# A change to a kernel

A Trainium2 kernel in Tile. Each change is traced through the code before it is run; then its result is given, and at the end why.

## The inputs

From the reference program:

~~~python
D_MODEL = 1024
BATCH = 1
SEQ = 2048
DEPTH = 1
HEAD_DIM = 64
ATT_WIDTH = D_MODEL // 2
N_ATT_HEADS = ATT_WIDTH // HEAD_DIM
DIL_PATTERNS = ((128, 1), (512, 4), (2048, 16))
POOL_WIDTH = D_MODEL - ATT_WIDTH
POOL_WINDOWS = (2, 4, 8, 16)
N_POOL_GROUPS = len(POOL_WINDOWS)
POOL_GROUP_DIM = POOL_WIDTH // N_POOL_GROUPS
IN_WIDTH = 3 * ATT_WIDTH + POOL_WIDTH
MIX_WIDTH = ATT_WIDTH + POOL_WIDTH
D_FF = ((8 * D_MODEL // 3 + 127) // 128) * 128
CONV_WIDTH = 3
PLE_DIM = 256
EPS = 1e-6
kernel_name = "hybrid_dilated_attn_multiscale_pool_block"
_drawn_inputs = setup_inputs
def setup_inputs(seed: int = 0) -> dict:
    key = jax.random.key(seed)
    ks = jax.random.split(key, 20)
    f32 = jnp.float32
    def nrm(k, shape, scale):
        return jax.random.normal(k, shape, f32) * scale
    return {
        "x": nrm(ks[0], (BATCH, SEQ, D_MODEL), 1.0),
        "p": nrm(ks[1], (DEPTH, BATCH, SEQ, PLE_DIM), 1.0),
        "ln_mix": 1.0 + nrm(ks[2], (DEPTH, D_MODEL), 0.02),
        "w_in": nrm(ks[3], (DEPTH, D_MODEL, IN_WIDTH), D_MODEL ** -0.5),
        "pool_w": nrm(ks[4], (DEPTH, N_POOL_GROUPS, POOL_GROUP_DIM, POOL_GROUP_DIM), POOL_GROUP_DIM ** -0.5),
        "pool_scale": 1.0 + nrm(ks[5], (DEPTH, POOL_WIDTH), 0.1),
        "w_out": nrm(ks[6], (DEPTH, MIX_WIDTH, D_MODEL), MIX_WIDTH ** -0.5),
        "ln_ffn": 1.0 + nrm(ks[7], (DEPTH, D_MODEL), 0.02),
        "w_up": nrm(ks[8], (DEPTH, D_MODEL, 2 * D_FF), D_MODEL ** -0.5),
        "conv_w": nrm(ks[9], (DEPTH, CONV_WIDTH, 2 * D_FF), CONV_WIDTH ** -0.5),
        "conv_b": nrm(ks[10], (DEPTH, 2 * D_FF), 0.02),
        "w_down": nrm(ks[11], (DEPTH, D_FF, D_MODEL), D_FF ** -0.5),
        "ln_ple": 1.0 + nrm(ks[12], (DEPTH, D_MODEL), 0.02),
        "w_ple_gate": nrm(ks[13], (DEPTH, D_MODEL, D_MODEL), D_MODEL ** -0.5),
        "w_ple": nrm(ks[14], (DEPTH, PLE_DIM, D_MODEL), PLE_DIM ** -0.5),
        "ln_final": 1.0 + nrm(ks[15], (D_MODEL,), 0.02),
    }
def setup_inputs(seed=0):
    import zlib
    import numpy as np
    out = dict(_drawn_inputs(seed))
    spreads = {}
    factors = {'ln_mix': 4.524, 'ln_ffn': 4.694, 'conv_b': 4.798, 'ln_ple': 8.0, 'ln_final': 2.861}
    for name, (base, spread) in spreads.items():
        noise = np.random.default_rng([zlib.crc32(name.encode()), seed]).standard_normal(out[name].shape)
        drawn = base * np.exp(spread * noise) if base else spread * noise
        out[name] = __import__('jax').numpy.asarray(drawn.astype(out[name].dtype))
    for name, factor in factors.items():
        out[name] = (out[name] * factor).astype(out[name].dtype)
    return out
~~~

## The kernel

This version passes the check below. Parts that the changes do not touch are left out, as marked.

~~~python
import math
from contextlib import ExitStack
import concourse.bass as bass
import concourse.tile as tile
from concourse import mybir
from concourse.masks import make_identity
from concourse._compat import with_exitstack
F32 = mybir.dt.float32
F32R = mybir.dt.float32r
AF = mybir.ActivationFunctionType
ALU = mybir.AluOpType
PSUM = bass.MemoryType.PSUM
DRAM = bass.MemoryType.DRAM
P = 128
D = 1024
KD = D // P
S = 2048
H = 8
DH = 64
NPAIR = H // 2
FF = 2816
NF = FF // P
CH = 512
NCH = S // CH
NQ = S // P
PLE = 256
KP = PLE // P
# ... lines 28 to 31 left out
V_MIX, V_FFN, V_PLE, V_FIN = 0, 8, 16, 24
# ... lines 33 to 38 left out
def fp(ap):
    return ap.bitcast(F32)
def rdma(nc, dst, src):
    nc.sync.dma_start(fp(dst) if dst.dtype == F32R else dst, fp(src) if src.dtype == F32R else src)
# ... lines 43 to 45 left out
    def later(self, n, fn):
        self.todo.append([n, fn])
    def tick(self):
        due = []
        for e in self.todo:
            e[0] -= 1
            if e[0] <= 0:
                due.append(e)
        for e in due:
            self.todo.remove(e)
            e[1]()
    def flush(self):
        while self.todo:
            self.tick()
def split(nc, hi, lo, src, low=None):
    nc.scalar.copy(hi, src)
    (low or nc.gpsimd).tensor_tensor(lo, src, fp(hi), op=ALU.subtract)
def mm3(nc, ps, wh, wl, ah, al, first, last):
    nc.tensor.matmul(ps, wh, ah, start=first, stop=False)
    nc.tensor.matmul(ps, wh, al, start=False, stop=False)
    nc.tensor.matmul(ps, wl, ah, start=False, stop=last)
def rms_scale(nc, g, st, acc, n=CH):
    nj = n // P
    for j in range(nj):
        nc.tensor.matmul(st[:, j : j + 1], acc[:, j * P : (j + 1) * P], g.ones, start=True, stop=True)
    ms = g.tiny.tile([P, 4], F32, tag="ms", bufs=2, name="ms")
    nc.scalar.activation(ms[:, :nj], st[:, :nj], AF.Identity, bias=g.eps, scale=1.0 / D)
    pw = g.tiny.tile([P, 4], F32, tag="pw", bufs=8, name="pw")
    nc.gpsimd.tensor_tensor(pw[:, :nj], ms[:, :nj], g.mhalf[:, :nj], op=ALU.pow)
    return pw
def spread_prep(nc, g, pool, pw, n=CH):
    nj = n // P
    ph = g.tiny.tile([P, 4], F32R, tag="ph", bufs=2, name="ph")
    pl = g.tiny.tile([P, 4], F32, tag="pl", bufs=2, name="pl")
    nc.vector.tensor_copy(ph[:, :nj], pw[:, :nj])
    nc.vector.tensor_tensor(pl[:, :nj], pw[:, :nj], fp(ph[:, :nj]), op=ALU.subtract)
    dgs = []
    for part in (fp(ph), pl):
        dg = g.f32r_tile(pool).rearrange("p (a b) -> p a b", a=4)
        nc.vector.tensor_tensor(
            dg[:, :nj],
            g.ident[:, None, :].to_broadcast([P, nj, P]),
            part[:, :nj, None].to_broadcast([P, nj, P]),
            op=ALU.mult,
        )
        dgs.append(dg)
    return dgs
def spread(nc, pool, g, bc, dgs, n=CH):
    nj = n // P
    for i, dg in enumerate(dgs):
        nc.tensor.matmul(bc[:, :n], g.onesr, dg[:, :nj].rearrange("p a b -> p (a b)"), start=i == 0, stop=i == 1)
    if pool is None:
        return bc
    inv = pool.tile([P, CH], F32, tag="inv", bufs=1, name="inv")
    nc.scalar.copy(inv[:, :n], bc[:, :n])
    return inv
def add_square(nc, pool, acc, src, first, nsq=1):
# ... lines 103 to 109 left out
def normed(nc, g, hi, lo, src, inv, col, eng=None):
    gain = g.vec[:, col : col + 1]
    (eng or nc.vector).tensor_tensor(src, src, inv, op=ALU.mult)
    nc.scalar.activation(hi, src, AF.Copy, scale=gain)
    nc.vector.scalar_tensor_tensor(lo, src, gain, fp(hi), op0=ALU.mult, op1=ALU.subtract)
def phase_project(tc, g, xT, w_in, pool_w, rcnt):
    nc = tc.nc
    tk = g.ticker
    NZ, NV = 6, 3
    chunks = [(0, 256), (256, 256)] + [(t, CH) for t in range(CH, S, CH)]
    with ExitStack() as ctx:
        wres = ctx.enter_context(tc.tile_pool(name="a_w", bufs=1, reuse_waits="tile"))
        sb = ctx.enter_context(tc.tile_pool(name="a_sb", bufs=1, reuse_waits="tile"))
        psum = ctx.enter_context(tc.tile_pool(name="a_ps", bufs=6, space=PSUM, reuse_waits="tile"))
        psum1 = ctx.enter_context(tc.tile_pool(name="a_ps1", bufs=1, space=PSUM, reuse_waits="tile"))
        def small(name):
            return sb.tile([P, CH], F32, tag="raw", bufs=3, name=name)
# ... lines 127 to 129 left out
        def load_w(pool, grp, k, tag, bufs, low=None):
            raw = small(f"wr{grp}_{k}")
            nc.sync.dma_start(raw, w_in[k * P : (k + 1) * P, grp * 512 : (grp + 1) * 512])
            hi = pool.tile([P, 512], F32R, tag=tag + "h", bufs=bufs, name=f"wh{grp}_{k}")
            lo = pool.tile([P, 512], F32R, tag=tag + "l", bufs=bufs, name=f"wl{grp}_{k}")
            split(nc, hi, lo, raw, low)
            return hi, lo
# ... lines 137 to 140 left out
        held = {}
        def squares(c):
            t0, n = chunks[c]
            st = Shared()
            st.n, st.xs = n, []
            st.acc = sb.tile([P, CH], F32, tag="acc", name="acc")
# ... lines 147 to 152 left out
        def scale(st):
            pw = rms_scale(nc, g, psum1.tile([P, CH], F32, tag="st", name="st"), st.acc, st.n)
            st.dgs = spread_prep(nc, g, sb, pw, st.n)
        def spread_(st):
            st.inv = spread(nc, None, g, psum1.tile([P, CH], F32, tag="st", name="bc"), st.dgs, st.n)
            st.hn = []
        def norm_k(st, k):
            hi = sb.tile([P, CH], F32R, tag="hnh", bufs=KD, name=f"hnh{k}")
            lo = sb.tile([P, CH], F32R, tag="hnl", bufs=KD, name=f"hnl{k}")
# ... lines 162 to 169 left out
        raw = small("pw_raw")
# ... lines 171 to 173 left out
        for c, (t0, n) in enumerate(chunks):
            cs = slice(t0, t0 + n)
            final = c == len(chunks) - 1
            nxt = None
            for gi, grp in enumerate((0, 1, 2, 3) if not final else (0, 1, 3, 2)):
# ... lines 179 to 183 left out
                nt = 4 if grp != 2 else n // P
                ps = [psum.tile([P, CH], F32, tag="b1", name=f"z{c}_{grp}_{j}") for j in range(nt)]
                for k in range(KD):
                    low = nc.vector if n < CH and k % 2 else nc.gpsimd
# ... lines 188 to 193 left out
                    ah, al = cur.hn[k]
                    for j in range(nt):
                        js = slice(j * P, (j + 1) * P)
# ... lines 197 to 203 left out
                for j in range(nt):
                    pj = ps[j][:, :n]
                    if grp == 0:
                        hi, lo = zt("qh")[:, :n], zt("ql")[:, :n]
# ... lines 208 to 211 left out
                    elif grp == 1:
                        hi, lo = zt("kh")[:, :n], zt("kl")[:, :n]
# ... lines 214 to 227 left out
def pool_branch(nc, g, sb, psum, c, q, ps, t0, n, tail, rc, pw_h, pw_l, zt, final):
    HALO = 15
    w = WINDOWS[q]
    cs = slice(t0, t0 + n)
# ... lines 232 to 259 left out
    def finish(dh, dlo):
        py = psum.tile([P, CH], F32, tag="py", name="py")[:, :n]
        mm3(nc, py, pw_h[:, q, :], pw_l[:, q, :], dh, dlo, True, True)
        sc = g.vec[:, V_PS + q : V_PS + q + 1]
        hi, lo = zt("mh")[:, :n], zt("ml")[:, :n]
        nc.scalar.activation(hi, py, AF.Copy, scale=sc)
        nc.vector.scalar_tensor_tensor(lo, py, sc, fp(hi), op0=ALU.mult, op1=ALU.subtract)
        nc.gpsimd.dma_start(fp(g.mh[4 + q][:, cs]), fp(hi))
        nc.gpsimd.dma_start(fp(g.ml[4 + q][:, cs]), fp(lo))
    if q == 0:
        means()
    else:
        g.ticker.later(2 * q, means)
def phase_attention(tc, g, mx, near_b, far_b):
    nc = tc.nc
    NS = H * NQ
    with ExitStack() as ctx:
        sb = ctx.enter_context(tc.tile_pool(name="b_sb", bufs=1, reuse_waits="tile"))
        ps_s = ctx.enter_context(tc.tile_pool(name="b_s", bufs=1, space=PSUM, reuse_waits="tile"))
        ps_t = ctx.enter_context(tc.tile_pool(name="b_t", bufs=2, space=PSUM, reuse_waits="tile"))
        ps_o = ctx.enter_context(tc.tile_pool(name="b_o", bufs=1, space=PSUM, reuse_waits="tile"))
        heads, steps, groups, pairs = {}, {}, {}, {}
        def load_qk(h):
            t = heads[h] = Shared()
            pr, e = h // 2, h % 2
            rows = slice(DH * e, DH * e + DH)
            t.qhh = sb.tile([P, S], F32R, tag="qhh", bufs=2, name=f"qhh{h}")
            t.qll = sb.tile([P, S], F32R, tag="qll", bufs=2, name=f"qll{h}")
            t.ks = sb.tile([P, S], F32R, tag="ks", bufs=2, name=f"ks{h}")
            t.nb = sb.tile([P, 640], F32, tag="nb", bufs=2, name=f"nb{h}")
            t.fb = sb.tile([P, P], F32, tag="fb", bufs=2, name=f"fb{h}")
            for half in range(2):
                hs = slice(half * DH, half * DH + DH)
                rdma(nc, t.qhh[hs], g.qh[pr][rows, :])
                rdma(nc, t.ks[hs], (g.kh if half == 0 else g.kl)[pr][rows, :])
                rdma(nc, t.qll[hs], g.ql[pr][rows, :])
            nc.sync.dma_start(t.fb, far_b[h])
# ... lines 297 to 299 left out
            t.kr = t.ks.rearrange("p (i r) -> p r i", r=16)
        def load_v(h):
# ... lines 302 to 306 left out
            for q in range(4):
                v1 = sb.tile([P, 4, P], F32R, tag="v1", bufs=7, name=f"v1_{h}_{q}")
                v3 = sb.tile([P, 4, P], F32R, tag="v3", bufs=6, name=f"v3_{h}_{q}")
                rdma(nc, v1, near_v[:, 4 * q : 4 * q + 4, h, :])
                rdma(nc, v3, far_v[:, 4 * q : 4 * q + 4, h, :])
                t.v1.append(v1)
                t.v3.append(v3)
        def scores(s):
            h, n = divmod(s, NQ)
            if s % (2 * NQ) == 0:
                pt = pairs[h // 2] = Shared()
                pt.st1 = mx.tile([P, 2, 2, NQ], F32, tag="st1", bufs=2, name="st1")
                pt.st3 = mx.tile([P, 2, 2, 16], F32, tag="st3", bufs=2, name="st3")
                pt.s1 = mx.tile([P, S], F32, tag="s1", bufs=2, name="s1")
                pt.s3 = mx.tile([P, 16, P], F32, tag="s3", bufs=2, name="s3")
            t, pt, e = heads[h], pairs[h // 2], h % 2
# ... lines 323 to 332 left out
            qs = slice(n * P, (n + 1) * P)
            for qq, first in ((t.qhh, True), (t.qll, False)):
                for dst, c0, cw in parts:
                    nc.tensor.matmul(dst, qq[:, qs], t.ks[:, c0 : c0 + cw], start=first, stop=not first, skip_group_check=True)
# ... lines 337 to 342 left out
            nm1 = pt.st1[:, 0, e, n : n + 1]
            nm3 = pt.st3[:, 0, e, n : n + 1]
# ... lines 345 to 347 left out
            nc.vector.tensor_tensor_reduce(tt[:, 640:], fv, t.fb, 1.0, BIG, ALU.add, ALU.min, nm3)
            ee = sb.tile([P, 768], F32, tag="ee", bufs=2, name="ee")
            nc.scalar.activation(
                ee[:, 640 - w : 640], tt[:, 640 - w : 640], AF.Exp, bias=nm1, scale=-1.0, accum_out=pt.st1[:, 1, e, n : n + 1]
            )
            nc.scalar.activation(
                ee[:, 640:], tt[:, 640:], AF.Exp, bias=nm3, scale=-1.0, accum_out=pt.st3[:, 1, e, n : n + 1]
            )
            st = steps[s] = Shared()
            st.ee, st.nb = ee, nb
        def turn(s):
            st = steps[s]
            st.tp = ps_t.tile([P, 1024], F32, tag="t", name="tp")
            for b in range(5 - st.nb, 6):
                bs = slice(b * P, (b + 1) * P)
                nc.tensor.transpose(st.tp[:, bs], st.ee[:, bs], g.ident)
        def high(s):
            if s % 4 == 0:
                gr = groups[s // 4] = Shared()
                gr.h = sb.tile([P, 24, P], F32R, tag="pth", bufs=2, name="pth")
                gr.l = sb.tile([P, 24, P], F32R, tag="ptl", bufs=2, name="ptl")
            gr, st = groups[s // 4], steps[s]
            m = s % 4
            b0, b1 = 6 * m + 5 - st.nb, 6 * m + 6
            st.src = st.tp[:, (5 - st.nb) * P : 6 * P]
            st.dh = gr.h[:, b0:b1, :].rearrange("p a b -> p (a b)")
            st.dl = gr.l[:, b0:b1, :].rearrange("p a b -> p (a b)")
            nc.scalar.copy(st.dh, st.src)
        def low(s):
            st = steps.pop(s)
            nc.vector.tensor_tensor(st.dl, st.src, fp(st.dh), op=ALU.subtract)
        def near_pv(gi, kbs):
            gr, t, q0 = groups[gi], heads[gi // 4], 4 * (gi % 4)
            for kb in kbs:
# ... lines 382 to 387 left out
                for pt in (gr.h, gr.l):
                    nc.tensor.matmul(
                        gr.o1[:, lo_m * P : (hi_m + 1) * P],
                        t.v1[kt // 4][:, kt % 4, :],
                        pt[:, b0 : b1 + 1 : 5, :],
                        start=(kb == 0 and pt is gr.h),
                        stop=(last and pt is gr.l),
                        skip_group_check=True,
                    )
        def far_pv(gi, ms):
            gr, t = groups[gi], heads[gi // 4]
            for m in ms:
                dst = gr.o3[:, m * P : (m + 1) * P]
                vv = t.v3[gi % 4][:, m, :]
                nc.tensor.matmul(dst, vv, gr.h[:, 6 * m + 5, :], start=True, stop=False, skip_group_check=True)
                nc.tensor.matmul(dst, vv, gr.l[:, 6 * m + 5, :], start=False, stop=True, skip_group_check=True)
        def halves_sum(dst, o, e, copy, tail):
            ev = sb.tile([P, CH], F32, tag="ev", bufs=3, name="ev")
            copy(ev, o)
            ot = sb.tile([P, CH], F32, tag="ot", bufs=2, name="ot")
            mine = slice(DH * e, DH * e + DH)
            other = slice(DH * (1 - e), DH * (1 - e) + DH)
            (nc.scalar if tail else nc.sync).dma_start(ot[mine], ev[other])
            nc.gpsimd.tensor_tensor(dst, ev[mine], ot[mine], op=ALU.add)
        def values(gi, part):
            gr = groups[gi]
            h, q = divmod(gi, 4)
            pt, e = pairs[h // 2], h % 2
            mine = slice(DH * e, DH * e + DH)
            if part == 0:
                gr.o1 = ps_o.tile([P, CH], F32, tag="o1", name="o1")
                near_pv(gi, (0, -4))
            elif part == 1:
                gr.o3 = ps_o.tile([P, CH], F32, tag="o3", name="o3")
                near_pv(gi, (-1, -3))
                far_pv(gi, (0,))
            elif part == 2:
                near_pv(gi, (-2, 1))
                far_pv(gi, (1,))
# ... lines 427 to 439 stand in the diff
            for s in range(NS + 10):
                if s < NS:
                    h, n = divmod(s, NQ)
                    if n == 3 and h + 1 < H:
                        load_qk(h + 1)
                    if n == 14 and h + 1 < H:
                        load_v(h + 1)
                    scores(s)
                if 0 <= s - 1 < NS:
                    turn(s - 1)
                v = s - 6
                if 0 <= v < NS:
                    values(v // 4, v % 4)
                if 0 <= s - 1 < NS:
                    high(s - 1)
                if 0 <= s - 2 < NS:
                    low(s - 2)
                v = s - 10
                if 0 <= v < NS and v % 4 == 0:
                    values_end(v // 4)
                for pr in range(NPAIR):
                    base = (pr + 1) * 2 * NQ
                    if s == base + 2:
                        mix_stats(nc, g, mx, ps_o, pr, pairs[pr])
# ... lines 464 to 472 stand in the diff
    tp = psum.tile([P, CH], F32, tag="o3", name="tps")
# ... lines 474 to 482 stand in the diff
def mix_weights(nc, g, sb, pr, pt):
    sn, st3 = pt.sn, pt.st3
    def sm(name):
        return sb.tile([P, 2, 16], F32, tag=name, name=name)
    lo = sm("lo")
    nc.vector.tensor_tensor(lo, sn[:, 0], st3[:, 0], op=ALU.min)
    wts = sb.tile([P, 2, 2, 16], F32, tag="wts", name="wts")
    ex = sb.tile([P, 2, 2, 16], F32, tag="ex", name="ex")
    nc.gpsimd.tensor_tensor(ex[:, 0], lo, sn[:, 0], op=ALU.subtract)
    nc.gpsimd.tensor_tensor(ex[:, 1], lo, st3[:, 0], op=ALU.subtract)
    nc.scalar.activation(wts, ex, AF.Exp)
    d1, d3 = sm("d1"), sm("d3")
    nc.gpsimd.tensor_tensor(d1, wts[:, 0], sn[:, 1], op=ALU.mult)
    nc.gpsimd.tensor_tensor(d3, wts[:, 1], st3[:, 1], op=ALU.mult)
    nc.gpsimd.tensor_tensor(d1, d1, d3, op=ALU.add)
    rs = sm("rs")
# ... lines 499 to 505 stand in the diff
    cs = slice(c * CH, (c + 1) * CH)
    eng = nc.gpsimd if pr < NPAIR - 1 else nc.vector
    wb = []
    for a in range(2):
        w = sb.tile([P, CH], F32, tag=f"wb{a}", bufs=1, name=f"wb{a}")
        nc.sync.dma_start(
            w, g.wd[pr][2 * a : 2 * a + 2, None, cs].to_broadcast([2, DH, CH])
        )
        wb.append(w)
    m1 = sb.tile([P, CH], F32, tag="m1", bufs=1, name="m1")
    m3 = sb.tile([P, CH], F32, tag="m3", bufs=1, name="m3")
    eng.tensor_tensor(m1, pt.s1[:, cs], wb[0], op=ALU.mult)
    eng.tensor_tensor(
        m3.rearrange("p (i r) -> p i r", r=16),
        pt.s3.rearrange("p r i -> p i r")[:, c * 32 : c * 32 + 32, :],
        wb[1].rearrange("p (i r) -> p i r", r=16),
        op=ALU.mult,
    )
    eng.tensor_tensor(m1, m1, m3, op=ALU.add)
    pt.m1 = m1
def mix_store(nc, g, sb, pr, pt, c):
    cs = slice(c * CH, (c + 1) * CH)
    eng = nc.gpsimd if pr < NPAIR - 1 else nc.vector
    hi = sb.tile([P, CH], F32R, tag="ah", bufs=1, name="ah")
    lo = sb.tile([P, CH], F32R, tag="al", bufs=1, name="al")
    nc.vector.tensor_copy(hi, pt.m1)
    eng.tensor_tensor(lo, pt.m1, fp(hi), op=ALU.subtract)
    rdma(nc, g.mh[pr][:, cs], hi)
    rdma(nc, g.ml[pr][:, cs], lo)
# ... lines 535 to 541 stand in the diff
        psum = ctx.enter_context(tc.tile_pool(name="c_ps1", bufs=4, space=PSUM, reuse_waits="tile"))
        def bank(name):
            return psum.tile([P, CH], F32, tag="b1", name=name)
        def bank2(name):
            return ps2.tile([P, 1024], F32, tag="b2", name=name)
        def load_w(src, name, low=None):
            raw = sb.tile([P, 1024], F32, tag="raw", bufs=2, name="r" + name)
            nc.sync.dma_start(raw, src)
            hi = sb.tile([P, 1024], F32R, tag="wh", bufs=NW, name="h" + name)
            lo = sb.tile([P, 1024], F32R, tag="wl", bufs=NW, name="l" + name)
            split(nc, hi, lo, raw, low)
            return hi, lo
# ... lines 554 to 561 stand in the diff
        def new_acc():
            return sb.tile([P, CH], F32, tag="acc", bufs=2, name="acc")
        hn2 = {}
        rows = lambda w, k: w[k * P : (k + 1) * P, :]
        cctx = ExitStack()
        cb = cctx.enter_context(tc.tile_pool(name="c_c", bufs=1, reuse_waits="tile"))
        ks = [4, 5, 6, 7, 0, 1, 2, 3]
        wo = {}
        for i, k in enumerate(ks):
            low = nc.vector if i % 2 else nc.gpsimd
            wo[k] = load_w(rows(w_out, k), f"wo{k}", low) if i < NW else load_w2(cb, rows(w_out, k), f"wo{k}", low)
        hnp = None
        def hn_tiles(c, k):
            hi = hnp.tile([P, CH], F32R, tag="hnh", bufs=16, name=f"hnh{c}_{k}")
            lo = hnp.tile([P, CH], F32R, tag="hnl", bufs=16, name=f"hnl{c}_{k}")
            return hi, lo
        def load_mix(c, k):
            cs = slice(c * CH, (c + 1) * CH)
            mh = cb.tile([P, CH], F32R, tag="mh", bufs=8, name=f"mh{c}_{k}")
            ml = cb.tile([P, CH], F32R, tag="ml", bufs=8, name=f"ml{c}_{k}")
            rdma(nc, mh, g.mh[k][:, cs])
            rdma(nc, ml, g.ml[k][:, cs])
# ... lines 584 to 599 stand in the diff
            mix = {k: load_mix(c, k) for k in ks[:split_at]}
            acc = new_acc()
            hs, xs = [], []
            pss = []
            def part(grp, kk):
                for k in kk:
                    for j in range(4):
                        js = slice((4 * grp + j) * P, (4 * grp + j + 1) * P)
                        mm3(nc, pss[grp][j], wo[k][0][:, js], wo[k][1][:, js], *mix[k], k == ks[0], k == ks[-1])
                    tk.tick()
            def begin(grp):
                if grp == 0:
                    pss.append([bank(f"o{c}_{j}") for j in range(4)])
                else:
                    two = [bank2(f"o{c}_{4 + 2 * j}") for j in range(2)]
                    pss.append([two[j // 2][:, (j % 2) * CH : (j % 2 + 1) * CH] for j in range(4)])
                for j in range(4):
                    x = cb.tile([P, CH], F32, tag="xh1", bufs=10, name=f"xc{c}")
                    nc.sync.dma_start(x, xT[4 * grp + j, :, cs])
                    xs.append(x)
            def end(grp):
                for j in range(4):
                    jj = 4 * grp + j
                    nc.vector.tensor_tensor(xs[jj], pss[grp][j], xs[jj], op=ALU.add)
                    nc.scalar.dma_start(g.h1[jj][:, cs], xs[jj])
                    add_square(nc, sb, acc, xs[jj], jj == 0)
                    hs.append(xs[jj])
            if c == 0:
                for grp in range(2):
                    begin(grp)
                    part(grp, ks[:7])
                for cc in range(NCH):
                    mix_products(nc, g, mx, NPAIR - 1, last_pair, cc)
                    mix_store(nc, g, mx, NPAIR - 1, last_pair, cc)
                mxs.close()
                hnp = ctx.enter_context(tc.tile_pool(name="c_hn", bufs=1, side="right", reuse_waits="tile"))
                mix[ks[7]] = load_mix(c, ks[7])
                for grp in range(2):
                    part(grp, ks[7:])
                    end(grp)
            else:
                for grp in range(2):
                    begin(grp)
# ... lines 643 to 653 stand in the diff
            for gi, fs in enumerate(groups):
                order += [("u", half, wh * NF + f) for f in fs for wh in range(2)]
                if gi > 0:
                    order += [("d", half, f) for f in groups[gi - 1]]
            order += [("d", half, f) for f in groups[-1]]
        order += [("g", 0, k) for k in range(NW)]
        units, nload = {}, [0]
        def ahead(n):
            while nload[0] < min(n, len(order)):
                kind, half, i = key = order[nload[0]]
                src = {"u": lambda: w_up[i], "d": lambda: rows(w_down, i), "g": lambda: rows(w_gate, i)}[kind]()
                units[key] = load_w(src, f"{kind}{half}_{i}")
                nload[0] += 1
# ... lines 667 to 675 stand in the diff
            nc.scalar.activation(dst, ps, AF.Identity, bias=cb_, scale=cw[2])
# ... lines 677 to 685 stand in the diff
            pss = [bank2(f"up{half}_{f}_{w}") for w in range(2)]
            ws = [None, None]
            turns = [(w, c) for c in range(2) for w in range(2)] if first else [(w, c) for w in range(2) for c in range(2)]
            ys = []
            for w, c in turns:
                if ws[w] is None:
                    ws[w] = unit("u", half, w * NF + f)
                wh, wl = ws[w]
                for k in range(KD):
                    ksl = slice(k * P, (k + 1) * P)
                    mm3(nc, pss[w][:, c * CH : (c + 1) * CH], wh[:, ksl], wl[:, ksl], *hn2[2 * half + c, k], k == 0, k == KD - 1)
                tk.tick()
                if c == 1:
                    y = fb.tile([P, 1024], F32, tag="y", bufs=3, name="y")
                    conv(y, pss[w], w * NF + f, half)
# ... lines 701 to 708 stand in the diff
            wd = [unit("d", half, f) for f in fs]
            for c in range(2):
                for j in range(KD):
                    js = slice(j * P, (j + 1) * P)
                    ps = bank("dn")
                    for i in range(len(fs)):
                        a = [z[:, c * CH : (c + 1) * CH] for z in acts[i]]
                        mm3(nc, ps, wd[i][0][:, js], wd[i][1][:, js], *a, i == 0, i == len(fs) - 1)
                    nc.vector.tensor_tensor(hs[c][j], hs[c][j], ps, op=ALU.add)
                    if done:
# ... lines 719 to 726 stand in the diff
                tmp = fb.tile([P, CH], F32, tag="nt", bufs=2, name="nt")
                nc.scalar.dma_start(tmp, src[k][:, cs])
                normed(nc, g, *hn2[key, k], tmp, inv, col + k, nc.gpsimd)
        def chunk(c):
            return slice(c * CH, (c + 1) * CH)
        for half in range(2):
# ... lines 733 to 754 stand in the diff
                nc.scalar.dma_start(g.h2[j][:, chunk(2 * half + c)], hs[c][j])
# ... lines 756 to 787 stand in the diff
            for k in range(KP):
                raw = db.tile([P, CH], F32, tag="nt", bufs=3, name="praw")
                nc.sync.dma_start(raw, pT[k, :, cs])
                hi = db.tile([P, CH], F32R, tag="pph", bufs=2, name="pph")
                lo = db.tile([P, CH], F32R, tag="ppl", bufs=2, name="ppl")
                split(nc, hi, lo, raw)
# ... lines 794 to 822 stand in the diff
                    nc.vector.scalar_tensor_tensor(hs[j], hs[j], gain, inv, op0=ALU.mult, op1=ALU.mult)
                    nc.scalar.dma_start(outT[j, :, cs], hs[j])
            tk.later(1, one)
        tk.flush()
@with_exitstack
def tile_layer(ctx, tc, xT, pT, vec, w_in, pool_w, w_out, w_up, w_down, w_gate, w_ple, near_b, far_b, rcnt, outT, upto=9):
    nc = tc.nc
    g = Shared()
    cst = ctx.enter_context(tc.tile_pool(name="cst", bufs=1))
    dr = ctx.enter_context(tc.tile_pool(name="dr", bufs=1, space=DRAM))
    g.ident = cst.tile([P, P], F32, tag="ident", name="ident")
    make_identity(nc, g.ident)
    g.ones = cst.tile([P, 1], F32, tag="ones", name="ones")
    nc.gpsimd.memset(g.ones, 1.0)
    g.onesr = cst.tile([P, P], F32R, tag="onesr", name="onesr")
    nc.vector.tensor_copy(g.onesr, g.ones.to_broadcast([P, P]))
    g.tiny = ctx.enter_context(tc.tile_pool(name="tiny", bufs=1))
    g.pw = {}
# ... lines 841 to 848 left out
    g.qh = per(NPAIR, [P, S], F32R, "qh")
    g.ql = per(NPAIR, [P, S], F32R, "ql")
    g.kh = per(NPAIR, [P, S], F32R, "kh")
    g.kl = per(NPAIR, [P, S], F32R, "kl")
    g.vs = dr.tile([NQ, P, H, 2, DH], F32R, tag="vs", name="vs")
    g.mh = per(KD, [P, S], F32R, "mh")
    g.ml = per(KD, [P, S], F32R, "ml")
    g.std = per(NPAIR, [64, P], F32, "std")
    g.wd = per(NPAIR, [4, S], F32, "wd")
    g.h1 = per(KD, [P, S], F32, "h1")
    g.h2 = per(KD, [P, S], F32, "h2")
    g.ticker = Ticker()
    with tc.manual_schedule(engines={mybir.EngineType.PE}):
        phase_project(tc, g, xT, w_in, pool_w, rcnt)
        if upto > 1:
            mxs = ExitStack()
            mx = mxs.enter_context(tc.tile_pool(name="b_mx", bufs=1, side="right", reuse_waits="tile"))
            last = phase_attention(tc, g, mx, near_b, far_b)
            if upto > 2:
                phase_rest(tc, g, mxs, mx, last, xT, pT, w_out, w_up, w_down, w_gate, w_ple, outT)
            else:
                mxs.close()
    return g
_INS = ["xT", "pT", "vec", "w_in", "pool_w", "w_out", "w_up", "w_down", "w_gate", "w_ple", "near_b", "far_b", "rcnt"]
def _layout(i):
# ... lines 874 to 882 left out
    one = (dn >= 0) & (dn <= 128)
    two = (dn >= 0) & (dn <= 512) & (dn % 4 == 0)
    df = 16 * (qi - np.arange(P)[None])
    for h in range(H):
        sl = 2.0 ** (-8.0 * (h + 1) / H)
        b = sl * dn - np.where(one & two, math.log(2.0), 0.0)
        near[h] = np.where(one | two, b, BIG).astype(f)
# ... lines 890 to 892 left out
    return {
        "xT": c(np.asarray(i["x"])[0].T).reshape(KD, P, S),
        "pT": c(np.asarray(i["p"])[0, 0].T).reshape(KP, P, S),
# ... lines 896 to 902 left out
        "w_out": c(np.asarray(i["w_out"])[0]),
        "w_up": c(np.asarray(i["w_up"])[0].reshape(KD, P, 2 * NF, P).transpose(2, 1, 0, 3).reshape(2 * NF, P, D)),
        "w_down": c(np.asarray(i["w_down"])[0]),
        "w_gate": c(np.asarray(i["w_ple_gate"])[0]),
# ... lines 907 to 911 left out
def kernel(**inputs):
# ... lines 913 to 918 left out
    for name in _INS:
        a = laid[name]
        arrays[f"in_{name}_dram"] = a
        args.append(nc.dram_tensor(f"in_{name}_dram", a.shape, mybir.dt.from_np(a.dtype), kind="ExternalInput").ap())
    out = nc.dram_tensor("out_0_dram", (KD, P, S), F32, kind="ExternalOutput").ap()
# ... lines 924 to 927 left out
~~~

## The check

Each version is built for the chip and then run in the instruction-level simulator with its race detector on. The run must end, and the outputs must be finite and agree with the reference within bounds. A version can fail by a data race, a semaphore race, a deadlock, NaN or inf, wrong values, a read of memory that it has not written, or a refusal by the build. The simulator fills memory that was never written with NaN and refuses most reads of bytes that still belong to an earlier tile. Tile gives a tile its slot at its first write; tiles of one tag take their slots in the order in which the code first writes them, while other ready work may be reordered; a deadlock over slots is found when the kernel is built.

## Change 1, to the kernel above

~~~diff
--- before.py
+++ after.py
@@ -427,13 +427,13 @@
             else:
                 near_pv(gi, (2, 3))
                 far_pv(gi, (2, 3))
-                halves_sum(pt.s1[mine, q * CH : (q + 1) * CH], gr.o1, e, nc.scalar.copy, gi >= 30)
+                halves_sum(pt.s1[mine, q * CH : (q + 1) * CH], gr.o1, e, nc.scalar.copy, gi >= 29)
         def values_end(gi):
             gr = groups.pop(gi)
             h, q = divmod(gi, 4)
             pt, e = pairs[h // 2], h % 2
             mine = slice(DH * e, DH * e + DH)
-            halves_sum(pt.s3[mine, 4 * q : 4 * q + 4, :].rearrange("p r i -> p (r i)"), gr.o3, e, nc.vector.tensor_copy, gi >= 30)
+            halves_sum(pt.s3[mine, 4 * q : 4 * q + 4, :].rearrange("p r i -> p (r i)"), gr.o3, e, nc.vector.tensor_copy, gi >= 29)
         with tc.manual_schedule(engines={mybir.EngineType.PE, mybir.EngineType.DVE, mybir.EngineType.Activation}):
             load_qk(0)
             load_v(0)
@@ -464,9 +464,9 @@
                     if s == base + 8:
                         mix_weights(nc, g, mx, pr, pairs[pr])
                     for c in range(NCH):
-                        if s == base + 11 + 5 * c:
+                        if s == base + 11 + 4 * c:
                             mix_products(nc, g, mx, pr, pairs[pr], c)
-                        if s == base + 15 + 5 * c:
+                        if s == base + 14 + 4 * c:
                             mix_store(nc, g, mx, pr, pairs[pr], c)
     return pairs[NPAIR - 1]
 def mix_stats(nc, g, sb, psum, pr, pt):
@@ -474,9 +474,10 @@
     nc.tensor.transpose(tp[:64, :P], pt.st1.rearrange("p a e n -> p (a e n)"), g.ident)
     sx = sb.tile([64, P], F32, tag="sx", name="sx")
     nc.vector.tensor_copy(sx, tp[:64, :P])
-    nc.sync.dma_start(g.std[pr], sx)
+    q = nc.sync if pr < NPAIR - 1 else nc.gpsimd
+    q.dma_start(g.std[pr], sx)
     pt.sn = sb.tile([P, 2, 2, 16], F32, tag="sn", name="sn")
-    nc.sync.dma_start(
+    q.dma_start(
         pt.sn.rearrange("p a e r -> p (a e) r"),
         g.std[pr].rearrange("(ae n) q -> ae (n q)", n=NQ).rearrange("ae (i r) -> i ae r", r=16),
     )
@@ -499,7 +500,7 @@
     nc.vector.reciprocal(rs, d1)
     for a in range(2):
         nc.gpsimd.tensor_tensor(wts[:, a], wts[:, a], rs, op=ALU.mult)
-    nc.sync.dma_start(
+    (nc.sync if pr < NPAIR - 1 else nc.gpsimd).dma_start(
         g.wd[pr].rearrange("ae (i r) -> i ae r", r=16), wts.rearrange("p a e r -> p (a e) r")
     )
 def mix_products(nc, g, sb, pr, pt, c):
@@ -535,7 +536,7 @@
 def phase_rest(tc, g, mxs, mx, last_pair, xT, pT, w_out, w_up, w_down, w_gate, w_ple, outT):
     nc = tc.nc
     tk = g.ticker
-    NW = 6
+    NW = 5
     with ExitStack() as ctx:
         sb = ctx.enter_context(tc.tile_pool(name="c_sb", bufs=1, reuse_waits="tile"))
         ps2 = ctx.enter_context(tc.tile_pool(name="c_ps2", bufs=2, space=PSUM, reuse_waits="tile"))
@@ -554,8 +555,8 @@
         def load_w2(pool, src, name, low=None):
             raw = sb.tile([P, 1024], F32, tag="raw", bufs=2, name="r" + name)
             nc.sync.dma_start(raw, src)
-            hi = pool.tile([P, 1024], F32R, tag="xh", bufs=2, name="h" + name)
-            lo = pool.tile([P, 1024], F32R, tag="xl", bufs=2, name="l" + name)
+            hi = pool.tile([P, 1024], F32R, tag="xh", bufs=3, name="h" + name)
+            lo = pool.tile([P, 1024], F32R, tag="xl", bufs=3, name="l" + name)
             split(nc, hi, lo, raw, low)
             return hi, lo
         g.f32r_tile = lambda pool: pool.tile([P, CH], F32R, tag="dg", bufs=2, name="dg")
@@ -584,16 +585,16 @@
             return mh, ml
         def out_norm(c, acc, hs):
             def one():
-                g.pw[c] = rms_scale(nc, g, bank2("st"), acc)
+                g.pw[c] = rms_scale(nc, g, bank2("st") if c < 3 else bank("st"), acc)
                 if c < 2:
                     dgs = spread_prep(nc, g, sb, g.pw[c])
-                    tk.later(3, lambda: two(dgs))
+                    tk.later(2, lambda: two(dgs))
             def two(dgs):
                 inv = spread(nc, sb, g, bank2("bc"), dgs)
                 for k in range(KD):
                     hn2[c, k] = hn_tiles(c, k)
                     normed(nc, g, *hn2[c, k], hs[k], inv, V_FFN + k)
-            tk.later(2, one)
+            tk.later(4, one)
         for c in range(NCH):
             cs = slice(c * CH, (c + 1) * CH)
             split_at = 7 if c == 0 else 8
@@ -643,11 +644,9 @@
                     part(grp, ks)
                     end(grp)
             out_norm(c, acc, hs)
-        tk.flush()
         cctx.close()
         fctx = ExitStack()
         fb = fctx.enter_context(tc.tile_pool(name="c_f", bufs=1, reuse_waits="tile"))
-        halo = fb.tile([P, 2 * NF, 2], F32, tag="halo", name="halo")
         order = []
         groups = [(f, f + 1) for f in range(0, NF, 2)]
         for half in range(2):
@@ -667,9 +666,12 @@
         used = [0]
         def unit(*key):
             used[0] += 1
-            ahead(used[0] + 3)
+            ahead(used[0] + 2)
             return units.pop(key)
+        halo = []
         def conv(dst, ps, f, half):
+            if not halo:
+                halo.append(fb.tile([P, 2 * NF, 2], F32, tag="halo", name="halo"))
             cw = [g.vec[:, V_CW + 2 * NF * i + f : V_CW + 2 * NF * i + f + 1] for i in range(3)]
             cb_ = g.vec[:, V_CB + f : V_CB + f + 1]
             W = 1024
@@ -677,9 +679,9 @@
             nc.vector.scalar_tensor_tensor(dst[:, 1:], ps[:, : W - 1], cw[1], dst[:, 1:], op0=ALU.mult, op1=ALU.add)
             nc.vector.scalar_tensor_tensor(dst[:, 2:], ps[:, : W - 2], cw[0], dst[:, 2:], op0=ALU.mult, op1=ALU.add)
             if half == 0:
-                nc.vector.tensor_copy(halo[:, f, :], ps[:, W - 2 : W])
+                nc.vector.tensor_copy(halo[0][:, f, :], ps[:, W - 2 : W])
             else:
-                hl = halo[:, f, :]
+                hl = halo[0][:, f, :]
                 nc.vector.scalar_tensor_tensor(dst[:, 0:1], hl[:, 1:2], cw[1], dst[:, 0:1], op0=ALU.mult, op1=ALU.add)
                 nc.vector.scalar_tensor_tensor(dst[:, 0:2], hl, cw[0], dst[:, 0:2], op0=ALU.mult, op1=ALU.add)
         def up(f, half, first):
@@ -701,8 +703,8 @@
                     ys.append(y)
             nc.scalar.activation(ys[0], ys[0], AF.Silu)
             nc.vector.tensor_tensor(ys[0], ys[0], ys[1], op=ALU.mult)
-            ah = fb.tile([P, 1024], F32R, tag="ah", bufs=3, name="ah")
-            al = fb.tile([P, 1024], F32R, tag="al", bufs=3, name="al")
+            ah = fb.tile([P, 1024], F32R, tag="ah", bufs=4, name="ah")
+            al = fb.tile([P, 1024], F32R, tag="al", bufs=4, name="al")
             split(nc, ah, al, ys[0])
             return ah, al
         def down(fs, acts, hs, half, done=None):
@@ -719,8 +721,7 @@
                         done(c, j)
                     if j % 4 == 3:
                         tk.tick()
-        def renorm(pw, src, cs, key, col, n=CH):
-            dgs = spread_prep(nc, g, sb, pw, n)
+        def renorm(dgs, src, cs, key, col, n=CH):
             inv = spread(nc, sb, g, bank("bc"), dgs, n)
             for k in range(KD):
                 hn2[key, k] = hn_tiles(key, k)
@@ -733,22 +734,27 @@
             hs = [[], []]
             prev = None
             for gi, fs in enumerate(groups):
-                acts = [up(f, half, gi == 0 and f == 0) for f in fs]
+                final = gi == len(groups) - 1
+                acts = [up(fs[0], half, gi == 0)]
+                if final:
+                    dgs = spread_prep(nc, g, sb, g.pw[2 if half == 0 else 4])
+                acts.append(up(fs[1], half, False))
                 if gi == 0:
                     for c in range(2):
                         for j in range(KD):
                             ht = fb.tile([P, CH], F32, tag="h", bufs=16, name=f"h{half}_{c}_{j}")
                             nc.sync.dma_start(ht, g.h1[j][:, chunk(2 * half + c)])
                             hs[c].append(ht)
-                if gi == len(groups) - 1:
+                if final:
                     if half == 0:
-                        for c in range(2, 4):
-                            renorm(g.pw[c], g.h1, chunk(c), c, V_FFN)
+                        renorm(dgs, g.h1, chunk(2), 2, V_FFN)
                     else:
-                        renorm(g.pw[4], g.h2, chunk(0), 4, V_PLE)
+                        renorm(dgs, g.h2, chunk(0), 4, V_PLE)
                 if prev is not None:
                     down(*prev, hs, half)
                 prev = (fs, acts)
+            if half == 0:
+                renorm(spread_prep(nc, g, sb, g.pw[3]), g.h1, chunk(3), 3, V_FFN)
             accs = [new_acc(), new_acc()]
             def done(c, j):
                 add_square(nc, sb, accs[c], hs[c][j], j == 0)
@@ -756,32 +762,33 @@
                 if j == KD - 1:
                     def fin(row=4 + 2 * half + c, acc=accs[c]):
                         g.pw[row] = rms_scale(nc, g, bank("st"), acc)
-                    tk.later(1, fin)
+                    tk.later(3, fin)
             down(*prev, hs, half, done)
-        tk.flush()
         fctx.close()
         db = ctx.enter_context(tc.tile_pool(name="c_d", bufs=1, reuse_waits="tile"))
         ahead(len(order))
         wg = [units.pop(("g", 0, k)) for k in range(NW)]
-        wg += [load_w2(db, rows(w_gate, k), f"wg{k}") for k in range(NW, KD)]
+        wg += [load_w2(db, rows(w_gate, k), f"wg{k}", nc.vector if k % 2 else None) for k in range(NW, KD)]
         wp = []
         for k in range(KP):
             raw = sb.tile([P, 1024], F32, tag="raw", bufs=2, name="rwp")
             nc.sync.dma_start(raw, rows(w_ple, k))
             hi = db.tile([P, 1024], F32R, tag="wph", bufs=2, name="wph")
             lo = db.tile([P, 1024], F32R, tag="wpl", bufs=2, name="wpl")
-            split(nc, hi, lo, raw)
+            split(nc, hi, lo, raw, nc.vector if k % 2 else None)
             wp.append((hi, lo))
         pieces = [(0, CH, 0, 4), (CH, CH, 0, 5), (2 * CH, CH, 0, 6), (3 * CH, CH, 0, 7)]
         def norm3(i):
             t0, n, off, row = pieces[i]
             dgs = spread_prep(nc, g, sb, g.pw[row])
-            inv = spread(nc, sb, g, bank2("bc"), dgs)
-            for k in range(KD):
-                hn2[row, k] = hn_tiles(row, k)
-                tmp = db.tile([P, CH], F32, tag="nt", bufs=3, name="nt")
-                nc.sync.dma_start(tmp, g.h2[k][:, t0 : t0 + n])
-                normed(nc, g, *hn2[row, k], tmp, inv, V_PLE + k)
+            def rest():
+                inv = spread(nc, sb, g, bank2("bc"), dgs)
+                for k in range(KD):
+                    hn2[row, k] = hn_tiles(row, k)
+                    tmp = db.tile([P, CH], F32, tag="nt", bufs=3, name="nt")
+                    nc.sync.dma_start(tmp, g.h2[k][:, t0 : t0 + n])
+                    normed(nc, g, *hn2[row, k], tmp, inv, V_PLE + k)
+            tk.later(2, rest)
         for i, (t0, n, off, row) in enumerate(pieces):
             cs = slice(t0, t0 + n)
             pp = []
@@ -794,29 +801,53 @@
                 pp.append((hi, lo))
             acc = new_acc()
             hs = []
-            for j in range(KD):
+            def gate(k, j, gp):
                 js = slice(j * P, (j + 1) * P)
+                mm3(nc, gp, wg[k][0][:, js], wg[k][1][:, js], *hn2[row, k], k == 0, k == KD - 1)
+            def embed(j, pl):
+                js = slice(j * P, (j + 1) * P)
+                for k in range(KP):
+                    mm3(nc, pl, wp[k][0][:, js], wp[k][1][:, js], *pp[k], k == 0, k == KP - 1)
+            def close(j, gp, pl):
                 ht = db.tile([P, CH], F32, tag="h3", bufs=11, name="h3")
                 nc.sync.dma_start(ht, g.h2[j][:, cs])
                 hs.append(ht)
-                gp = bank("gp")
-                for k in range(KD):
-                    mm3(nc, gp, wg[k][0][:, js], wg[k][1][:, js], *hn2[row, k], k == 0, k == KD - 1)
-                pl = bank("pl")
-                for k in range(KP):
-                    mm3(nc, pl, wp[k][0][:, js], wp[k][1][:, js], *pp[k], k == 0, k == KP - 1)
-                tk.tick()
                 sg = db.tile([P, CH], F32, tag="sg", bufs=2, name="sg")
                 nc.scalar.activation(sg, gp, AF.Sigmoid)
                 nc.vector.tensor_tensor(sg, sg, pl, op=ALU.mult)
                 nc.vector.tensor_tensor(ht, ht, sg, op=ALU.add)
                 add_square(nc, sb, acc, ht, j == 0)
-                if j == 1 and i + 1 < len(pieces):
-                    norm3(i + 1)
+            if i == 0:
+                for grp in range(2):
+                    gps = [bank("gp") for _ in range(4)]
+                    for k in range(KD):
+                        for j in range(4):
+                            gate(k, 4 * grp + j, gps[j])
+                        if k % 2:
+                            tk.tick()
+                    two = [bank2("pl") for _ in range(2)]
+                    pls = [two[j // 2][:, (j % 2) * CH : (j % 2 + 1) * CH] for j in range(4)]
+                    for j in range(4):
+                        embed(4 * grp + j, pls[j])
+                    for j in range(4):
+                        close(4 * grp + j, gps[j], pls[j])
+                    if grp == 0:
+                        norm3(i + 1)
+            else:
+                for j in range(KD):
+                    gp = bank("gp")
+                    for k in range(KD):
+                        gate(k, j, gp)
+                    pl = bank("pl")
+                    embed(j, pl)
+                    tk.tick()
+                    close(j, gp, pl)
+                    if j == 2 and i + 1 < len(pieces):
+                        norm3(i + 1)
             def one(acc=acc, hs=hs, cs=cs):
                 dgs = spread_prep(nc, g, sb, rms_scale(nc, g, bank2("st"), acc))
-                tk.later(1, lambda: two(dgs, hs, cs))
-            def two(dgs, hs, cs):
+                tk.later(1, lambda: two_(dgs, hs, cs))
+            def two_(dgs, hs, cs):
                 inv = spread(nc, sb, g, bank2("bc"), dgs)
                 for j in range(KD):
                     gain = g.vec[:, V_FIN + j : V_FIN + j + 1]
~~~

### Trace

1. The hunks, in order.
 - Attention: the `ot` swap DMA goes to the scalar queue from `gi >= 29`. The mix steps move to `base + 11 + 4 * c` and `base + 14 + 4 * c`.
 - `mix_stats`, `mix_weights`: for the last pair, DMAs through `g.std` and `g.wd` go on the gpsimd queue.
 - `phase_rest`: `NW` 6 to 5 (tags `wh`, `wl`); `xh`, `xl` bufs 2 to 3.
 - `out_norm`: `st` from `bank` when c is 3; delays 4 and 2. `tk.flush()` before `cctx.close()` removed.
 - `halo` is made lazily; `ahead(used[0] + 2)`; `ah`, `al` bufs 3 to 4.
 - `renorm` takes `dgs`; chunk 3 moves after the group loop.
 - `fin` delay 1 to 3; the `tk.flush()` before `fctx.close()` removed.
 - Some splits go to DVE; `norm3` gets a delayed `rest`; piece 0 runs four `gp` banks at a time, k outermost.

2. Mix timing, one-buffer `m1`. Products run at 11, 15, 19, 23 past the base, stores at 14, 18, 22, 26. Each store reads `pt.m1` before the next product rebinds it. The last pair is not mixed in this loop, since `s` ends at 137 while base + 11 is 139; it is mixed in `phase_rest`. Closed by the arithmetic.

3. Queue swap for gi 29 and for the last pair's DMAs. `halves_sum` writes `ev` with `copy(ev, o)` before the DMA is issued. The `g.std` write and read use one tile, and so do the `wts` write and later `wb` read of `g.wd`; Tile generates the semaphores, so shared queue order is not what carries them. A DMA may be issued from gpsimd, and none of these casts or transposes.

4. Space. In `c_sb`, losing one `wh` and one `wl` frees 2 × 4096 = 8192 bytes a partition. `c_c` and `c_d` each gain one `xh` and one `xl`, 8192 bytes; `c_f` gains one `ah` and one `al`, 8192 bytes. Each phase nets zero. With NW = 5, `w_out` needs 3 `load_w2` tiles and there are 3.

5. Weight slots in up and down. The first up holds two weights, and `ahead(used + 2)` loads two beyond: 4 of 5 slots. A down pair holds two plus two ahead. Five are enough.

6. `out_norm` delays, c 0 to 2. `part` ticks once per k, eight a group. `one` of chunk 0 fires at tick 4 of chunk 1, `two` at tick 6, both inside group 0, where `bank2` is not held by accumulation: group 0 uses four `bank` tiles, and group 1's `bank2` tiles begin later. Does `xh1` with 10 bufs jam? Tiles 11 and 12 wait for `hs[0]`, `hs[1]` of chunk 0, freed by `normed` in `two`. Those loads feed only `end(0)`, after part 0, so PE reaches `two` without them.

7. Chunk 3 after the removed flush. `one` fires at the fourth tick of the first `up`. It takes `bank("st")`; `up` accumulates in `bank2`, and the `b1` tiles of chunk 3 group 0 are already evacuated by `end(0)`. `acc` lives in `sb`, not in the closed `cctx`. `g.pw[3]` exists long before its `spread_prep`. This one closes.

8. `halo` and `renorm`. `halo[0]` is first written in half 0 for every f, then read in half 1. `hn2[2, k]` takes the slots of `hn2[0, k]` after the last up of half 0; `hn2[3, k]` takes those of `hn2[1, k]`. `dgs` prepared before the second up of the final group is used in the `renorm` that follows it, with no other `dg` between. `hn2[4, k]` takes the slots of `hn2[2, k]` after the last up of half 1.

9. `fin` without the flush, half 0. `down` ticks at j = 3 and j = 7, after `done`. For c = 0, `later(3, fin)` is queued at j = 7, then ticks to 2; c = 1, j = 3 makes it 1; j = 7 makes it 0, and it fires. For c = 1, it is queued at j = 7 and that tick leaves 2. It fires at the second tick of half 1's first `up`, where `b1` is idle. `g.pw[5]` is set.

10. `fin` in half 1. Row 6 fires at the last tick of `down`; row 7 is left with count 2. Between that and the pieces loop there is `fctx.close()`, `ahead`, the `wg` and `wp` loads and the definitions, with no tick. Piece 0 then does `gps = [bank("gp") for _ in range(4)]`, followed by `for k in range(KD)` with `if k % 2: tk.tick()`. At k = 1 the count is 1; at k = 3 it is 0, and `fin` runs `rms_scale(nc, g, bank("st"), acc)`.

11. Which slot can that `st` get? `bank` uses tag `b1` in `c_ps1` with `bufs=4`. The four `gp` tiles were first written at k = 0 and hold all four. PSUM has 8 banks, and `ps2` has two tiles of two banks, so there is no fifth. The `st` tile's first write is the `matmul(st[:, j : j + 1], ...)` of `rms_scale`, on PE. It must wait for the release of `gps[0]`.

12. When is `gps[0]` released? Its last reader is `nc.scalar.activation(sg, gp, AF.Sigmoid)` in `close`, which needs the accumulation finished at k = 7 (`k == KD - 1`). Those gate matmuls are traced after the `st` matmuls. Could PE run them first? `with tc.manual_schedule(engines={mybir.EngineType.PE})` surrounds all phases, so PE keeps code order, and the Trainium skill's TensorE page says matmuls start and complete in program order, with only weight loads pulled ahead. So `st` waits for k = 4 to 7, which stand behind it. The cycle is closed on every schedule.

13. The remainder. `norm3(1)` prepares `dgs` after group 0; `rest` runs in group 1 at k = 3, with `bank2("bc")`, free once the group 0 `pl` tiles are read. In pieces 1 to 3 `one`, `two_` and `norm3` fall at j = 0, 1 and 2, and `rest` at j = 4, so the two `dg` slots are not doubly held. No other hold of `b1` crosses a tick that fires a `bank` request.

14. Weighing. No earlier race, unwritten read or space refusal appears. The deferred row 7 statistics ask for a fifth `b1` bank in the middle of four open accumulations, with PE in code order. The forecast is a deadlock over slots, found while the kernel is built.

Verdict before the run: it deadlocks (chance of passing: 4 in 100).

### Result

The version deadlocked.

~~~text
DeadlockException: Deadlock detected!
Tile st_18776 (needed by I-18777, InstMatmult from kernel.py::70) is waiting for a slot of tag 'b1' of pool 'c_ps1' (bufs=4); all of that tag's slots are held by gp_18724, gp_18725, gp_18726, gp_18727.
Tile nt_18981 (needed by I-18982, InstDMACopy from kernel.py::789) is waiting for a slot of tag 'nt' (without tag= or offset=, a tile's tag is its name) of pool 'c_d' (bufs=3); all of that tag's slots are held by nt_18960, nt_18967, nt_18974.
Tile h3_19336 (needed by I-19337, InstDMACopy from kernel.py::813) is waiting for a slot of tag 'h3' (without tag= or offset=, a tile's tag is its name) of pool 'c_d' (bufs=11); all of that tag's slots are held by h3_18859, h3_18866, h3_18875, h3_18884, h3_19088, h3_19097, h3_19106, h3_19115, h3_19186, h3_19246, h3_19287.
If the tiles on a line above must be live at the same time, raise bufs= for their tag or give some of them another tag.
  line 955, in kernel: with tile.TileContext(nc) as tc:
~~~

## Trying a fix

Steps 10 to 12 found it: `st_18776` is row 7's statistics tile, and the holders `gp_18724` to `gp_18727` are piece 0's open accumulations. The `nt` and `h3` lines follow from the stopped PE. Row 7 needs a bank outside `b1`; `ps2` is idle there.

~~~diff
--- before.py
+++ after.py
@@ -762,5 +762,5 @@
                 if j == KD - 1:
                     def fin(row=4 + 2 * half + c, acc=accs[c]):
-                        g.pw[row] = rms_scale(nc, g, bank("st"), acc)
+                        g.pw[row] = rms_scale(nc, g, bank2("st") if row == 7 else bank("st"), acc)
                     tk.later(3, fin)
             down(*prev, hs, half, done)
~~~

At k = 3 of piece 0 both `b2` slots have been read by the last `conv` calls, and the `pl` tiles come only after k = 7, so `st` gets a slot and its `ms` activation frees it. Rows 4 to 6 keep `bank`, which row 5 needs because `up` holds both `b2` tiles. No space is added. A second fault could still have been hidden behind the deadlock, in the later `rest` timing, but the recount shows none. Chance of passing: 88 in 100.

The patched version passed the check.

The run confirms that with row 7 in `b2` the build, the race detector and the values all pass; the patched version was not run on a chip. The patch cures the fault for the check. It keeps the raised delay, the removed flushes and the four-bank gate loop. In exchange, the first two `pl` tiles now share the `b2` slots with that statistics tile.

## Why change 1 failed

A callback that takes a PSUM slot must not fire between the first and last matmul of accumulations that hold every slot of its tag, when PE keeps code order. The order comes from `manual_schedule`, the slot count from the pool.

Before the change, `tk.later(1, fin)` ran `fin` at the very tick after it was queued, and the flush before `fctx.close()` would have run any remainder. Piece 0 also held only one `gp` and one `pl` bank across a tick.

On a chip. The build stops while the instructions are being ordered, so no program exists and nothing reaches a chip.

The trace in hindsight. The forecast was right. Steps 10 to 12 decided it and hold.

Step 13 is false in one detail: "In pieces 1 to 3 `one`, `two_` and `norm3` fall at j = 0, 1 and 2, and `rest` at j = 4". The guard `i + 1 < len(pieces)` with four pieces lets `norm3` and `rest` run there only in pieces 1 and 2. The conclusion on `dg` slots is unaffected.

The deadlock itself said nothing of the queue steps. The patched version passed with those parts of the change in place, so none of them brought a second fault that the check sees.

To carry over. When a callback's delay is raised, a flush of deferred callbacks is removed, or more accumulations are held open across a tick, count each remaining callback down to the tick where it fires, and check that the PSUM tag it asks for has a slot not held by an accumulation that PE, in code order, can finish only after it.
